# A change to a kernel

A Trainium2 kernel in raw Bass. Each change is traced through the code before it is run; then its result is given, and at the end why.

## The inputs

From the reference program:

~~~python
D_MODEL = 2048
BATCH = 1
SEQ = 256
DEPTH = 1
DEC_BATCH = 8
DEC_SEQ = 4
PAST_LEN = 2048
PAGE_SIZE = 128
MIX_WIDTH = D_MODEL
MLSTM_WIDTH = MIX_WIDTH // 2
MLSTM_HEADS = 4
MLSTM_HEAD_DIM = MLSTM_WIDTH // MLSTM_HEADS
MLSTM_CHUNK = 64
SSM_WIDTH = MIX_WIDTH - MLSTM_WIDTH
SSM_GROUP = 16
SSM_GROUPS = SSM_WIDTH // SSM_GROUP
SSM_STATE = 64
PLE_DIM = 256
PEER_HEADS = 8
PEER_KEYS = 128
PEER_EXPERTS = PEER_KEYS * PEER_KEYS
PEER_TOPK = 16
PEER_KEY_DIM = 128
PEER_BLOCK = 128
EPS = 1e-6
OFF_Q = 0
OFF_K = OFF_Q + MLSTM_WIDTH
OFF_V = OFF_K + MLSTM_WIDTH
OFF_O = OFF_V + MLSTM_WIDTH
OFF_I = OFF_O + MLSTM_WIDTH
OFF_F = OFF_I + MLSTM_HEADS
OFF_U = OFF_F + MLSTM_HEADS
IN_COLS = OFF_U + SSM_WIDTH
kernel_name = 'hymba_mlstm_s5_peer_decode_step'
~~~

The reference program's inputs, by name, type and shape:

~~~text
x_prompt: float32 [1, 256, 2048]
x_sample: float32 [8, 4, 2048]
state_mlstm_C: float32 [1, 8, 4, 256, 256]
state_mlstm_n: float32 [1, 8, 4, 256]
state_mlstm_m: float32 [1, 8, 4]
state_ssm_re: float32 [1, 8, 64, 64]
state_ssm_im: float32 [1, 8, 64, 64]
p_prompt: float32 [1, 1, 256, 256]
p_sample: float32 [1, 8, 4, 256]
norm_mix: float32 [1, 2048]
w_in: float32 [1, 2048, 5128]
b_igate: float32 [1, 4]
b_fgate: float32 [1, 4]
mlstm_norm: float32 [1, 1024]
ssm_A_re: float32 [1, 64, 64]
ssm_A_im: float32 [1, 64, 64]
ssm_B_re: float32 [1, 64, 64, 16]
ssm_B_im: float32 [1, 64, 64, 16]
ssm_C_re: float32 [1, 64, 16, 64]
ssm_C_im: float32 [1, 64, 16, 64]
ssm_D: float32 [1, 64, 16]
ssm_log_dt: float32 [1, 64]
w_glu: float32 [1, 1024, 1024]
b_glu: float32 [1, 1024]
w_out: float32 [1, 2048, 2048]
norm_ffn: float32 [1, 2048]
peer_w_q: float32 [1, 2048, 1024]
peer_keys: float32 [1, 8, 2, 128, 64]
peer_u: float32 [1, 16384, 2048]
peer_v: float32 [1, 16384, 2048]
norm_ple: float32 [1, 2048]
w_ple_gate: float32 [1, 2048, 2048]
w_ple_proj: float32 [1, 256, 2048]
norm_final: float32 [2048]
~~~

## The kernel

This version passes the check below. Parts that the changes do not touch are left out, as marked.

~~~python
from contextlib import ExitStack
import math
# ... lines 3 to 8 stand in the diff
AX = mybir.AxisListType
P = 128
D = 2048
KD = D // P
TP, NB, NS = 256, 8, 4
TS = NB * NS
T = TP + TS
TOK = [(0, 128), (128, 128), (256, TS)]
H, DH = 4, 256
MW = H * DH
G, SP_, GC = 64, 64, 16
NJ = G * SP_ // P
CH = 16
NCH = TP // CH
PH, PK, TK = 8, 128, 16
PLE = 256
EPS = 1e-6
WB = 256
# ... lines 27 to 29 left out
O_Z = 2 * NJ * T
O_U = O_Z + 32 * T
O_MIX = O_U + 8 * T
O_EX = O_MIX + 16 * T
# ... lines 34 to 42 stand in the diff
    def do(self, ins, sem=None):
        s = self.chain if sem is None else sem
        ins.then_inc(s, 1)
        self.n[s.name] = self.n.get(s.name, 0) + 1
        self.open[s.name] = s
    def settle(self):
        for name, s in self.open.items():
            n = self.n[name]
            if self.per is not None:
                i, per = self.per
                self.eng.wait_ge(s, i * per.get(name, 0) + n)
            else:
                self.eng.wait_ge(s, n)
        self.open = {}
    def loop(self, i, per):
        self.per, self.at = (i, per), dict(self.n)
    def leave(self, trips):
        per = self.per[1]
        for name, n in self.n.items():
            assert n - self.at.get(name, 0) == per.get(name, 0), (name, n - self.at.get(name, 0))
            self.n[name] = self.at.get(name, 0) + trips * per.get(name, 0)
        self.per = None
def build(nc, ins, outs):
# ... lines 66 to 79 stand in the diff
        ones = sb("ones", [P, P])
        iota = sb("iota", [P, P])
        gv = sb("gv", [P, 88])
        rstd = sb("rstd", [P, T])
        rs = sb("rs", [P, T])
        gel = sb("gel", [P, 2, T])
# ... lines 86 to 90 left out
        par = ex3[:, 0, 200:208]
# ... lines 92 to 97 stand in the diff
            if len(shape) == 2:
                ap = ap.rearrange("p (a b) -> p a b", b=shape[1])
            elif len(shape) == 3:
                ap = ap.rearrange("p (a b c) -> p a b c", b=shape[1], c=shape[2])
            return ap
# ... lines 103 to 105 left out
        zT = wk(O_Z, 32, T)
        uT = wk(O_U, 8, T)
        mix = wk(O_MIX, 16, T)
# ... lines 109 to 125 left out
        ds = bass.ds
# ... lines 127 to 135 left out
        def pe_linear(pe, name, rhs):
            base, nb, kt = STREAM[name]
            def blk(i, s, first):
                pe.wait_ge(sem(f"w_in{s}"), 16 * (base // 2 + 1) + i * 16)
                for c in range(2):
                    if not first:
                        pe.wait_ge(sem("mm_freed"), i * 4 + (2 * base + 2 * s + c - 3))
                    for k in range(kt):
                        m = pe.matmul(ps[2 * s + c][:, 0:T],
                                      ring[:, s, k * WB + c * P:k * WB + (c + 1) * P], rhs[:, k, :],
                                      start=(k == 0), stop=(k == kt - 1))
                    m.then_inc(sem("mm_done"), 1)
            i0 = 0
            if base == 0:
                blk(0, 0, True)
                blk(0, 1, True)
                i0 = 1
            with pe.Fori(i0, nb // 2) as i:
                blk(i, 0, False)
                blk(i, 1, False)
        def act_norm(act, n):
            for q in range(4):
                o_act.do(act.activation(nT[:, 4 * q:4 * q + 4, :], hT[:, 4 * q:4 * q + 4, :], ACT.Square),
# ... lines 159 to 172 stand in the diff
            o.settle()
            o.do(v.tensor_tensor(t, r, r, ALU.mult))
            o.settle()
            o.do(v.scalar_tensor_tensor(t, t, -0.5, x, ALU.mult, ALU.mult))
# ... lines 177 to 182 stand in the diff
            Ar, Ai, dre, th, mag, sn, sh, k, c, t, are, aim, fre, fim = R[:14]
# ... lines 184 to 325 left out
        CR = [wk(4096 * i, NB, 2, DH) for i in range(2)]
# ... lines 327 to 342 left out
        hb, hsq = r4[:, 0:2, :], r4[:, 2:4, :]
# ... lines 344 to 402 left out
            pe.wait_ge(sem("mm_freed"), 2 * (STREAM["glu"][0] + 4))
# ... lines 404 to 493 left out
        def act_mlstm(act, o):
# ... lines 495 to 507 left out
            for g in range(12):
                arr, rest = divmod(g, 6)
                i, half = divmod(rest, 2)
# ... lines 511 to 519 left out
            for h in range(H):
# ... lines 521 to 530 left out
                o.do(act.activation(hsq, hb, ACT.Square), sem("hsq_done"))
                act.wait_ge(sem("hms_ready"), h + 1)
# ... lines 533 to 538 stand in the diff
            v.wait_ge(sem("ml_in"), 32)
# ... lines 540 to 554 left out
            first = r4[:, :, TP:T:NS]
# ... lines 556 to 577 left out
            for i in range(3):
                for h in range(H):
                    n = TOK[i][1]
                    a = ktok[0:n, i, h * DH:(h + 1) * DH]
# ... lines 582 to 587 stand in the diff
                if h >= 2:
                    v.wait_ge(sem("num_done"), 2 * (h - 1))
                for i, (lo, hi, t0) in enumerate(((0, 256, 0), (256, 384, 128), (384, 416, TP))):
                    n = TOK[i][1]
                    o.do(v.tensor_scalar(S[0:n, lo:hi], r5[0:n, h, t0:t0 + hi - lo], cols[0:n, 4 * i + h:4 * i + h + 1],
                                         0.0, ALU.subtract, ALU.max), sem("sarg_ready") if i == 2 else None)
# ... lines 594 to 623 left out
                for b in range(NB):
                    v.wait_ge(sem("cn_done"), NB * h + b + 1)
                    cs = CR[h % 2][:, b].rearrange("p a b -> p (a b)")
# ... lines 627 to 631 left out
                o.do(v.tensor_tensor(ncol[:, 1:9, h, :], ntmp, ps[5][:, 2:18].rearrange("p (a b) -> p a b", b=2),
                                     ALU.add), sem("nc_read"))
                v.wait_ge(sem("hss_done"), h + 1)
                o.do(v.tensor_scalar(rs[:], ps[1][:, 0:T], 1.0 / DH, EPS, ALU.mult, ALU.add), sem("hms_ready"))
                v.wait_ge(sem("hsd_ready"), h + 1)
                newton(v, o, rstd[:], rs[:], r7[:, 0, :])
                for e in range(2):
                    o.do(v.scalar_tensor_tensor(hb[:, e, :], hb[:, e, :], gv[:, 64 + 2 * h + e:65 + 2 * h + e], rstd[:],
                                                ALU.mult, ALU.mult))
# ... lines 641 to 648 stand in the diff
        scr = wk(4352, 3, 16 * PK)
        tv = wk(10496, 16, TK)
        ti = work[:, 10752:11008].bitcast(U32).rearrange("p (a b) -> p a b", b=TK)
# ... lines 652 to 659 left out
        gsum = wk(17152, 2, PH)
# ... lines 661 to 697 stand in the diff
            for g in range(2):
                for j in range(4):
                    h = 4 * g + j
                    m = pe.transpose(ps[4 + g][:, j * P:(j + 1) * P], keyn[:, 2 * h:2 * h + 2, :].rearrange("p a b -> p (a b)"),
# ... lines 702 to 708 stand in the diff
# ... lines 709 to 731 left out
            with pe.Fori(1, NP_) as i:
# ... lines 733 to 797 stand in the diff
                     sem("key_copied"))
            for i, (t0, n) in enumerate(TOK):
                for b in range(4):
                    act.wait_ge(sem("scr_done"), 4 * i + b + 1)
                    dst = scr[0:n, i, :].rearrange("p (h c k) -> p h c k", c=2, k=PK)[:, 4 * (b // 2):4 * (b // 2) + 4, b % 2, :]
                    o.do(act.copy(dst, ps[b][0:n, 0:512].rearrange("p (h k) -> p h k", k=PK)), sem("scr_copied"))
# ... lines 804 to 809 left out
            for q in range(3):
                o.do(act.copy(ex3[:, q, :], ps[4 + q][:, 0:T]), sem("ex3_copied"))
            with act.Fori(0, NP_) as i:
                o.loop(i, {"g_copied": 2})
                for s in range(2):
                    act.wait_ge(sem("g_done"), i * 2 + (s + 1))
# ... lines 816 to 849 stand in the diff
                v.wait_ge(sem("scr_copied"), 4 * i + 4)
                s3 = scr[0:n, i, :].rearrange("p (a k) -> p a k", k=PK)
                o.settle()
                def best16(src, m, val, idx):
# ... lines 854 to 903 left out
            with v.Fori(1, NP_) as i:
# ... lines 905 to 907 left out
# ... lines 908 to 942 stand in the diff
# ... lines 943 to 946 left out
# ... lines 947 to 965 stand in the diff
# ... lines 966 to 968 left out
        def pe_tail(pe):
# ... lines 970 to 976 left out
# ... lines 977 to 992 stand in the diff
                        pe.wait_ge(sem("e_copied"), c - 1)
# ... lines 994 to 996 left out
# ... lines 997 to 1005 stand in the diff
# ... lines 1006 to 1009 left out
                for j in range(4):
# ... lines 1011 to 1037 stand in the diff
                i, q = divmod(g, 4)
                n = TOK[i][1]
# ... lines 1040 to 1057 stand in the diff
                n = TOK[i][1]
# ... lines 1059 to 1062 left out
        def _(sp):
            for i, (t0, n) in enumerate(TOK):
                src = ins["x_prompt"][0, t0:t0 + n, :] if i < 2 else ins["x_sample"].rearrange("b s d -> (b s) d")
                sp.dma_start(xin[0:n, i, :], src).then_inc(sem(f"x_in{i}"), 16)
            v = sem("vec_in")
            at = 0
# ... lines 1069 to 1076 left out
            def weights(name, src, c0):
                base, nb, kt = STREAM[name]
                w = src.rearrange("(k p) n -> p k n", p=P)
                first = 0
                if base == 0:
                    for s in range(2):
                        sp.dma_start(ring[:, s, 0:kt * WB].rearrange("p (k n) -> p k n", n=WB),
                                     w[:, :, c0 + s * WB:c0 + (s + 1) * WB]).then_inc(sem(f"w_in{s}"), 16)
                    first = 1
                with sp.Fori(first, nb // 2) as i:
                    for s in range(2):
                        sp.wait_ge(sem("mm_done"), i * 4 + 2 * (base + s) - 2)
                        sp.dma_start(ring[:, s, 0:kt * WB].rearrange("p (k n) -> p k n", n=WB),
                                     w[:, :, ds(i * (2 * WB) + (c0 + s * WB), WB)]).then_inc(sem(f"w_in{s}"), 16)
            w_in = ins["w_in"][0]
            s5 = sem("s5_in")
            for q, name in enumerate(AB):
                sp.dma_start(r32[0:NJ, q, :], ins[name][0].rearrange("(j g) p -> j (g p)", g=2)).then_inc(s5, 16)
            sp.dma_start(dtr[0:NJ, :], ins["ssm_log_dt"][0].rearrange("(j g) -> j g", g=2)).then_inc(s5, 16)
            for q, name in enumerate(("re", "im")):
                sp.dma_start(Bn[q], ins[f"ssm_B_{name}"][0].rearrange("(j g) p c -> (g p) j c", g=2)).then_inc(s5, 16)
                sp.dma_start(Cn[q], ins[f"ssm_C_{name}"][0].rearrange("(u r) c p -> (r c) u p", r=8)).then_inc(s5, 16)
# ... lines 1099 to 1102 left out
            weights("u", w_in, 4 * MW + 8)
# ... lines 1104 to 1111 stand in the diff
        def _(pool):
# ... lines 1113 to 1141 left out
        def _(pe):
# ... lines 1143 to 1157 left out
            pe.wait_ge(sem("n_ready"), KD)
# ... lines 1159 to 1191 left out
            pe.wait_ge(sem("mm_freed"), 8)
# ... lines 1193 to 1220 left out
            pe_linear(pe, "glu", uT)
# ... lines 1222 to 1231 stand in the diff
        def _(act):
            o_act.eng = act
# ... lines 1234 to 1247 left out
            def copy_tiles(name, dst, fn=None):
                base, nb, kt = STREAM[name]
                def one(i, b, peeled=False):
                    act.wait_ge(sem("mm_done"), i * 4 + (2 * base + b + 1))
                    src = ps[b][:, 0:T]
                    d = dst[:, b, :] if peeled else dst[:, ds(i * 4 + b, 1), :]
                    if not peeled:
                        src = src.unsqueeze(1)
                    o.do(act.copy(d, src), sem("mm_freed"))
# ... lines 1257 to 1269 left out
            for g in range(8):
                dst = [BT, CT][g // 4][(g // 2) % 2]
                half = g % 2
# ... lines 1273 to 1285 left out
            o.do(act.copy(sout[:, 2:6, :], ps[7][:, 0:512].rearrange("p (a b) -> p a b", b=P)), sem("sout_ready"))
            o.do(act.activation(zT[:, 24:32, :], zT[:, 24:32, :], ACT.Sigmoid), sem("og_ready"))
            base = STREAM["glu"][0]
            for c in range(8):
                act.wait_ge(sem("mm_done"), 2 * base + c + 1)
                if c >= 2:
                    act.wait_ge(sem("glu_ready"), c - 1)
# ... lines 1293 to 1300 stand in the diff
        def _(v):
# ... lines 1302 to 1318 left out
            for u in range(8):
                v.wait_ge(sem("y_done"), u + 1)
                o.do(v.scalar_tensor_tensor(uT[:, u, :], uT[:, u, :], gv[:, 80 + u:81 + u], ps[4 + u % 2][:, 0:T],
                                            ALU.mult, ALU.add), sem("y_sum"))
            base = STREAM["glu"][0]
            for c in range(8):
# ... lines 1325 to 1340 stand in the diff
        "p_prompt", "p_sample", "norm_mix", "w_in", "b_igate", "b_fgate", "mlstm_norm", "ssm_A_re", "ssm_A_im",
        "ssm_B_re", "ssm_B_im", "ssm_C_re", "ssm_C_im", "ssm_D", "ssm_log_dt", "w_glu", "b_glu", "w_out", "norm_ffn",
# ... lines 1343 to 1346 left out
def kernel(**inputs):
# ... lines 1348 to 1351 left out
    arrays, ins = {}, {}
    for name in _INS:
        a = np.ascontiguousarray(inputs[name])
        arrays[f"in_{name}"] = a
        ins[name] = nc.dram_tensor(f"in_{name}", a.shape, mybir.dt.from_np(a.dtype), kind="ExternalInput").ap()
# ... lines 1357 to 1360 left out
~~~

## The check

Each version is built for the chip and then run in the instruction-level simulator with its race detector on. The run must end, and the outputs must be finite and agree with the reference within bounds. A version can fail by a data race, a semaphore race, a deadlock, NaN or inf, wrong values, a read of memory that it has not written, or a refusal by the build. The simulator fills memory that was never written with NaN and refuses most reads of bytes that still belong to an earlier tile.

## Change 1, to the kernel above

~~~diff
--- before.py
+++ after.py
@@ -3,6 +3,7 @@
 import concourse.bass as bass
 from concourse import mybir
 F32 = mybir.dt.float32
+F32R = mybir.dt.float32r
 U32 = mybir.dt.uint32
 ALU = mybir.AluOpType
 ACT = mybir.ActivationFunctionType
@@ -34,9 +35,13 @@
 WORK = P * T
 assert O_EX + 8 * T == WORK
 STREAM, _n = {}, 0
-for _name, _blocks, _kt in (("u", 4, KD), ("z", 16, KD), ("glu", 4, 8), ("out", 8, KD), ("wq", 4, KD)):
+for _name, _blocks, _kt in (("u", 4, KD), ("z", 16, KD), ("glu", 4, 8)):
     STREAM[_name] = (_n, _blocks, _kt)
     _n += _blocks
+TRIPLE, _n = {}, 0
+for _name, _tiles in (("out", KD), ("wq", 8), ("U", PK), ("gate", KD)):
+    TRIPLE[_name] = (_n, _tiles)
+    _n += _tiles
 class Own:
     def __init__(self, eng, chain):
         self.eng, self.chain, self.n, self.open, self.per = eng, chain, {}, {}, None
@@ -66,14 +71,17 @@
     ctx = ExitStack()
     with ctx:
         def sb(name, shape, dt=F32):
-            return ctx.enter_context(nc.sbuf_tensor(name, shape, dt))
+            base = nc.sbuf_base
+            t = ctx.enter_context(nc.sbuf_tensor(name, shape, dt))
+            sb_at[name] = -(-base // 32) * 32
+            return t
+        sb_at = {}
         sems = {}
         def sem(name):
             if name not in sems:
                 sems[name] = ctx.enter_context(nc.semaphore(name))
             return sems[name]
-        hT = sb("hT", [P, KD, T])
-        nT = sb("nT", [P, KD, T])
+        low = sb("low", [P, 2 * KD * T])
         ring = sb("ring", [P, 2, 4096])
         work = sb("work", [P, WORK])
         ident = sb("ident", [P, P])
@@ -92,6 +100,23 @@
         gb8 = ex3[0:8, 0, 208:209]
         rows8 = ex3[0:8, 1, :]
         ps = [ctx.enter_context(nc.psum_tensor(f"ps{i}", [P, 512], F32)) for i in range(8)]
+        low_at, ring_at, work_at = sb_at["low"], sb_at["ring"], sb_at["work"]
+        def alias(name, at, *shape, dt=F32R):
+            return nc.alloc_sbuf_tensor_at(name, [P, *shape], dt, offset=at)[:]
+        hT = low[:, 0:KD * T].rearrange("p (k t) -> p k t", t=T)
+        nT = low[:, KD * T:2 * KD * T].rearrange("p (k t) -> p k t", t=T)
+        mix_h = alias("mix_h", work_at + 4 * (O_Z + 8 * T), KD, T)
+        mix_l = alias("mix_l", work_at + 4 * O_MIX, KD, T)
+        ffn_h = alias("ffn_h", low_at + 4 * KD * T, KD, T)
+        ffn_l = alias("ffn_l", low_at, KD, T)
+        ple_h = alias("ple_h", work_at + 4 * 24000, KD, T)
+        ple_l = alias("ple_l", work_at + 4 * (24000 + KD * T), KD, T)
+        natural = [ring[:, 0, 2048 * s:2048 * s + 2048] for s in range(2)]
+        part_h = alias("part_h", ring_at + 16384, 4, 512)
+        part_l = alias("part_l", ring_at + 16384 + 8192, 4, 512)
+        act_h = alias("act_h", low_at + 4 * KD * T, 2, T)
+        act_l = alias("act_l", low_at + 4 * KD * T + 8 * T, 2, T)
+        spill = nc.dram_tensor("spill", [P, KD * T], F32).ap()
         def wk(off, *shape):
             n = math.prod(shape)
             ap = work[:, off:off + n]
@@ -159,14 +184,31 @@
                          sem("sq_done"))
             act.wait_ge(sem("ms_ready"), n + 1)
             o_act.do(act.activation(rstd[:], rs[:], ACT.Sqrt), sem("sd_ready"))
-        def dve_norm(v, o, n):
+        def dve_norm(v, o, n, high=None, lo=None):
             v.wait_ge(sem("ss_done"), n + 1)
             o.do(v.tensor_scalar(rs[:], ps[7][:, 0:T], 1.0 / D, EPS, ALU.mult, ALU.add), sem("ms_ready"))
             v.wait_ge(sem("sd_ready"), n + 1)
             newton(v, o, rstd[:], rs[:], gel[:, 0, :])
+            if high is not None and n == 1:
+                v.wait_ge(sem("h_spilled"), 16)
+            def lower(k):
+                v.wait_ge(sem("n_high"), (n - 1) * KD + k + 1)
+                o.do(v.tensor_tensor(lo[:, k, :], gel[:, k % 2, :], high[:, k, :].bitcast(F32), ALU.subtract),
+                     sem("n_ready"))
             for k in range(KD):
-                o.do(v.scalar_tensor_tensor(nT[:, k, :], hT[:, k, :], gv[:, 16 * n + k:16 * n + k + 1], rstd[:],
-                                            ALU.mult, ALU.mult), sem("n_ready"))
+                to = nT[:, k, :] if high is None else gel[:, k % 2, :]
+                if high is not None and k >= 2:
+                    v.wait_ge(sem("n_ready"), n * KD + k - 1)
+                o.do(v.scalar_tensor_tensor(to, hT[:, k, :], gv[:, 16 * n + k:16 * n + k + 1], rstd[:],
+                                            ALU.mult, ALU.mult), sem("n_ready" if high is None else "n_full"))
+                if high is not None and k:
+                    lower(k - 1)
+            if high is not None:
+                lower(KD - 1)
+        def act_norm_high(act, o, n, high):
+            for k in range(KD):
+                act.wait_ge(sem("n_full"), (n - 1) * KD + k + 1)
+                o.do(act.copy(high[:, k, :], gel[:, k % 2, :]), sem("n_high"))
         def newton(v, o, r, x, t):
             o.settle()
             o.do(v.reciprocal(r, r))
@@ -177,6 +219,80 @@
             o.settle()
             o.do(v.scalar_tensor_tensor(r, t, 1.5, r, ALU.add, ALU.mult))
             o.settle()
+        def in_pairs(eng, name, quarter, evac, per=None, o=None):
+            base, n = TRIPLE[name]
+            ev = evac or (lambda i, c, s: None)
+            lead = 1 if base == 0 else 0
+            quarter(0, 0, 0, 0 if base == 0 else 9)
+            if lead:
+                quarter(0, 1, 1, 1)
+                ev(0, 0, 0)
+                quarter(0, 2, 0, 9)
+                ev(0, 1, 1)
+            with eng.Fori(lead, n // 2 - 1) as i:
+                if o is not None:
+                    o.loop(i, per)
+                quarter(i, 1, 1, 9)
+                ev(i, 0, 0)
+                quarter(i, 2, 0, 9)
+                ev(i, 1, 1)
+                if o is not None:
+                    o.leave(n // 2 - 1 - lead)
+            e = n // 2 - 1
+            quarter(e, 1, 1, 9)
+            ev(e, 0, 0)
+            ev(e, 1, 1)
+        def tiles(sp, name, src):
+            base, n = TRIPLE[name]
+            lead = 0
+            if base == 0:
+                sp.wait_ge(sem("mm_done"), 2 * (STREAM["glu"][0] + STREAM["glu"][1]))
+                for s in range(2):
+                    sp.dma_start(natural[s].rearrange("p (k n) -> p k n", n=P), src(0, s)).then_inc(sem(f"nat_in{s}"), 16)
+                lead = 1
+            with sp.Fori(lead, n // 2) as i:
+                for s in range(2):
+                    sp.wait_ge(sem("low_done"), i * 8 + 4 * (base + s - 1))
+                    sp.dma_start(natural[s].rearrange("p (k n) -> p k n", n=P), src(i, s)).then_inc(sem(f"nat_in{s}"), 16)
+        def three(pe, bank, slot, k, rhs_h, rhs_l, start, stop):
+            j = (k % 4) * P
+            w_h, w_l = part_h[:, slot, j:j + P], part_l[:, slot, j:j + P]
+            pe.matmul(bank, w_h, rhs_h, start=start, stop=False)
+            pe.matmul(bank, w_h, rhs_l, start=False, stop=False)
+            return pe.matmul(bank, w_l, rhs_h, start=False, stop=stop)
+        def pe_quarter(pe, name, i, c, s, q, head, rhs_h, rhs_l):
+            base, _ = TRIPLE[name]
+            pe.wait_ge(sem("low_done"), i * 8 + (4 * (base + c) + q + 1))
+            if q == 0 and head > 1:
+                pe.wait_ge(sem("tile_freed"), i * 2 + (base + c - 1))
+            for k in range(4 * q, 4 * q + 4):
+                m = three(pe, ps[4 + s][:, 0:T], q, k, rhs_h[:, k, :], rhs_l[:, k, :], k == 0, k == KD - 1)
+            m.then_inc(sem("q_used"), 1)
+        def pe_triple(pe, name, rhs_h, rhs_l):
+            def quarter(i, c, s, head):
+                for q in range(4):
+                    pe_quarter(pe, name, i, c, s, q, head, rhs_h, rhs_l)
+            in_pairs(pe, name, quarter, None)
+        def high_parts(act, o, name, evac, per):
+            base, _ = TRIPLE[name]
+            def quarter(i, c, s, head):
+                act.wait_ge(sem(f"nat_in{s}"), i * 16 + 16 * ((base + c) // 2 + 1))
+                for q in range(4):
+                    if head > 0:
+                        act.wait_ge(sem("q_used"), i * 8 + (4 * (base + c) + q - 3))
+                    o.do(act.copy(part_h[:, q, :], natural[s][:, 512 * q:512 * q + 512]), sem("high_done"))
+            in_pairs(act, name, quarter, evac, {"high_done": 8, **per}, o)
+            o.open = {}
+        def low_parts(v, o, name, bank, evac, per):
+            base, _ = TRIPLE[name]
+            def quarter(i, c, s, head):
+                for q in range(4):
+                    v.wait_ge(sem("high_done"), i * 8 + (4 * (base + c) + q + 1))
+                    src = natural[s][:, 512 * q:512 * q + 512] if bank is None else bank(q)
+                    o.do(v.tensor_tensor(part_l[:, q, :], src, part_h[:, q, :].bitcast(F32), ALU.subtract),
+                         sem("low_done"))
+            in_pairs(v, name, quarter, evac, {"low_done": 8, **per}, o)
+            o.open = {}
         o_act = Own(None, sem("act_own"))
         def dve_s5_setup(v, o):
             R = [r32[0:NJ, q, :] for q in range(16)]
@@ -533,6 +649,13 @@
                 o.do(act.activation(rstd[:], rs[:], ACT.Sqrt), sem("hsd_ready"))
             act.wait_ge(sem("nrow_done"), 1)
             o.do(act.copy(nrow[0:72, :], ps[5][0:72, 0:P]), sem("nrow_copied"))
+        def split_mix(v, o, c0, n, name):
+            o.settle()
+            for c in range(c0, c0 + n):
+                o.do(v.tensor_copy(mix_h[:, c, :], mix[:, c, :]))
+            o.settle()
+            for c in range(c0, c0 + n):
+                o.do(v.tensor_tensor(mix_l[:, c, :], mix[:, c, :], mix_h[:, c, :].bitcast(F32), ALU.subtract), sem(name))
         def dve_mlstm(v, o):
             v.wait_ge(sem("mm_done"), 2 * (STREAM["z"][0] + STREAM["z"][1]))
             v.wait_ge(sem("ln_ready"), 1)
@@ -582,6 +705,7 @@
                     s = sem("col_copied") if (i, h) == (0, 0) else sem("kw_ready") if (i, h) == (2, H - 1) else None
                     o.do(v.tensor_scalar(a, a, cols[0:n, 12 + 4 * i + h:13 + 4 * i + h], DH ** -0.5, ALU.mult, ALU.mult), s)
             o.settle()
+            split_mix(v, o, 8, 8, "ys_split")
             v.wait_ge(sem("n0_copied"), 1)
             for h in range(H):
                 S, hs = S_[h % 2], h % 2
@@ -641,8 +765,8 @@
                 o.settle()
                 v.wait_ge(sem("og_ready"), 1)
                 for e in range(2):
-                    o.do(v.tensor_tensor(mix[:, 2 * h + e, :], hb[:, e, :], zT[:, 24 + 2 * h + e, :], ALU.mult),
-                         sem("hm_ready"))
+                    o.do(v.tensor_tensor(mix[:, 2 * h + e, :], hb[:, e, :], zT[:, 24 + 2 * h + e, :], ALU.mult))
+                split_mix(v, o, 2 * h, 2, "hm_ready")
         qpT = wk(0, 8, T)
         keyn = wk(2304, 16, 64)
         keyT = wk(3328, PH, PK)
@@ -661,37 +785,39 @@
         dense = wk(0, P, T)
         ohA = [ring[:, 1, 512 * s:512 * s + 512].rearrange("p (a b) -> p a b", b=P) for s in range(2)]
         ohB = [ring[:, 1, 1024 + 512 * s:1536 + 512 * s].rearrange("p (a b) -> p a b", b=P) for s in range(2)]
-        uN = [ring[:, 0, 2048 * s:2048 * s + 2048] for s in range(2)]
-        uX = [ring[:, 1, 2048 * s:2048 * s + 2048] for s in range(2)]
-        vR = [ring[:, s // 2, 2048 * (s % 2):2048 * (s % 2) + 2048] for s in range(4)]
         u_v = ins["peer_u"][0].rearrange("(a b) d -> a b d", b=PK)
         v_v = ins["peer_v"][0].rearrange("(a b) d -> a b d", b=PK)
-        WQ_END = 2 * sum(STREAM["wq"][:2])
+        WQ_END = sum(TRIPLE["wq"])
+        UB = TRIPLE["U"][0]
+        vh = alias("v_high", ring_at + 16384, 2, 1024)
+        vl = alias("v_low", ring_at + 16384 + 8192, 2, 1024)
         NP_ = 36
         def sp_peer(sp):
-            sp.wait_ge(sem("mm_done"), 2 * STREAM["wq"][0])
+            sp.wait_ge(sem("q_used"), 4 * KD)
             sp.dma_start(keyn, ins["peer_keys"][0].rearrange("h c k d -> k (h c) d")).then_inc(sem("key_in"), 16)
-            sp.wait_ge(sem("mm_done"), WQ_END)
+            sp.wait_ge(sem("low_done"), 4 * WQ_END)
             for s in range(2):
-                sp.dma_start(uN[s], u_v[:, s, :]).then_inc(sem(f"u_in{s}"), 16)
+                sp.dma_start(natural[s], u_v[:, s, :]).then_inc(sem(f"nat_in{s}"), 16)
             with sp.Fori(1, PK // 2) as i:
                 for s in range(2):
-                    sp.wait_ge(sem("ut_done"), i * 8 + (4 * s - 4))
-                    sp.dma_start(uN[s], u_v[:, ds(i * 2 + s, 1), :].rearrange("a b d -> a (b d)")).then_inc(
-                        sem(f"u_in{s}"), 16)
-            sp.wait_ge(sem("d_done"), PK)
+                    sp.wait_ge(sem("turned"), i * 8 + (4 * s - 4))
+                    sp.dma_start(natural[s], u_v[:, ds(i * 2 + s, 1), :].rearrange("a b d -> a (b d)")).then_inc(
+                        sem(f"nat_in{s}"), 16)
+            sp.wait_ge(sem("turned"), 4 * PK)
             for half in range(2):
                 cs = slice(half * 1024, half * 1024 + 1024)
                 first = 0
                 if half == 0:
-                    for s in range(4):
-                        sp.dma_start(vR[s].rearrange("p (a b) -> p a b", a=2), v_v[:, 2 * s:2 * s + 2, cs]).then_inc(
+                    for s in range(2):
+                        sp.dma_start(natural[s].rearrange("p (a b) -> p a b", a=2), v_v[:, 2 * s:2 * s + 2, cs]).then_inc(
                             sem(f"v_in{s}"), 16)
+                    sp.wait_ge(sem("q_used"), 4 * (UB + PK))
+                    sp.dma_start(low[:, 0:KD * T], spill).then_inc(sem("h_back"), 16)
                     first = 1
-                with sp.Fori(first, 16) as i:
-                    for s in range(4):
-                        sp.wait_ge(sem("v_done"), i * 4 + (64 * half + s - 3))
-                        sp.dma_start(vR[s].rearrange("p (a b) -> p a b", a=2), v_v[:, ds(i * 8 + 2 * s, 2), cs]).then_inc(
+                with sp.Fori(first, 32) as i:
+                    for s in range(2):
+                        sp.wait_ge(sem("vl_done"), i * 4 + (128 * half + 2 * s - 2))
+                        sp.dma_start(natural[s].rearrange("p (a b) -> p a b", a=2), v_v[:, ds(i * 4 + 2 * s, 2), cs]).then_inc(
                             sem(f"v_in{s}"), 16)
         def pe_peer(pe):
             pe.wait_ge(sem("key_in"), 16)
@@ -702,7 +828,7 @@
                                      ident[:])
                 m.then_inc(sem("key_done"), 1)
             pe.wait_ge(sem("key_copied"), 2)
-            pe.wait_ge(sem("mm_freed"), WQ_END)
+            pe.wait_ge(sem("tile_freed"), WQ_END)
             for i, (t0, n) in enumerate(TOK):
                 for g in range(2):
                     if i:
@@ -733,65 +859,53 @@
                 for s in range(2):
                     spread(i, s, False)
             pe.wait_ge(sem("g_copied"), 2 * NP_)
-            def turn(n2, s, off, first):
-                pe.wait_ge(sem(f"u_in{s}"), n2 * 16 + 16)
+            def turn(i, c, s, q, first=False):
+                if q == 0:
+                    pe.wait_ge(sem(f"nat_in{s}"), i * 16 + 16 * ((UB + c) // 2 + 1))
+                if not first:
+                    pe.wait_ge(sem("low_done"), i * 8 + (4 * (UB + c) + q - 3))
+                for j in range(4):
+                    k = 4 * q + j
+                    m = pe.transpose(ps[q][:, j * P:(j + 1) * P], natural[s][:, k * P:(k + 1) * P], ident[:])
+                m.then_inc(sem("turned"), 1)
+            def dots(i, c, s, last=False):
                 for q in range(4):
-                    if not first:
-                        pe.wait_ge(sem(f"ut_copied{q % 2}"), n2 * 4 + (2 * s - 2 + q // 2 + 1))
-                    for j in range(4):
-                        k = 4 * q + j
-                        m = pe.transpose(ps[q][:, j * P:(j + 1) * P], uN[s][:, k * P:(k + 1) * P], ident[:])
-                    m.then_inc(sem("ut_done"), 1)
-            def dots(n2, s, first):
-                for q in range(2):
-                    pe.wait_ge(sem(f"ut_copied{q}"), n2 * 4 + (2 * s + 2))
-                if not first:
-                    pe.wait_ge(sem("gelu_done"), n2 * 2 + (s - 1))
-                for k in range(KD):
-                    m = pe.matmul(ps[4 + s][:, 0:T], uX[s][:, k * P:(k + 1) * P], nT[:, k, :],
-                                  start=(k == 0), stop=(k == KD - 1))
-                m.then_inc(sem("d_done"), 1)
-            turn(0, 0, 0, True)
-            turn(0, 1, 0, False)
-            dots(0, 0, True)
-            turn(1, 0, 0, False)
-            dots(0, 1, True)
-            with pe.Fori(1, PK // 2 - 1) as i:
-                turn(i, 1, 0, False)
-                dots(i, 0, False)
-                turn(i + 1, 0, 0, False)
-                dots(i, 1, False)
-            e = PK // 2 - 1
-            turn(e, 1, 0, False)
-            dots(e, 0, False)
-            dots(e, 1, False)
-            pe.wait_ge(sem("act_ready"), PK)
-            pe.wait_ge(sem("gelu_done"), PK)
+                    if q < 2:
+                        turn(i, c, s, q + 2)
+                    elif not last:
+                        turn(i, c + 1, 1 - s, q - 2)
+                    pe_quarter(pe, "U", i, c, s, q, 9, ffn_h, ffn_l)
+            turn(0, 0, 0, 0, True)
+            turn(0, 0, 0, 1, True)
+            with pe.Fori(0, PK // 2 - 1) as i:
+                dots(i, 0, 0)
+                dots(i, 1, 1)
+            dots(PK // 2 - 1, 0, 0)
+            dots(PK // 2 - 1, 1, 1, True)
+            pe.wait_ge(sem("tile_freed"), UB + PK)
             for half in range(2):
                 if half:
                     pe.wait_ge(sem("pv_added"), 8)
-                def four(i, kind):
-                    for s in range(4):
-                        pe.wait_ge(sem(f"v_in{s}"), i * 16 + (256 * half + 16))
-                        for b in range(2):
-                            for c in range(8):
-                                m = pe.matmul(ps[c][:, 0:T], vR[s][:, b * 1024 + c * P:b * 1024 + (c + 1) * P],
-                                              work[:, ds(i * (8 * T) + (2 * s + b) * T, T)],
-                                              start=(kind == 0 and s == 0 and b == 0),
-                                              stop=(kind == 2 and s == 3 and b == 1))
+                def pair(i, kind):
+                    for s in range(2):
+                        pe.wait_ge(sem("vl_done"), i * 2 + (128 * half + s + 1))
+                        pe.wait_ge(sem("al_done"), i * 2 + (128 * half + s + 1))
+                        st_, sp_ = kind == 0 and s == 0, kind == 2 and s == 1
+                        for c in range(8):
+                            w_h, w_l = vh[:, s, c * P:(c + 1) * P], vl[:, s, c * P:(c + 1) * P]
+                            pe.matmul(ps[c][:, 0:T], w_h, act_h[:, s, :], start=st_, stop=False)
+                            pe.matmul(ps[c][:, 0:T], w_h, act_l[:, s, :], start=False, stop=False)
+                            m = pe.matmul(ps[c][:, 0:T], w_l, act_h[:, s, :], start=False, stop=sp_)
                         m.then_inc(sem("v_done"), 1)
-                four(0, 0)
-                with pe.Fori(1, 15) as i:
-                    four(i, 1)
-                four(15, 2)
+                pair(0, 0)
+                with pe.Fori(1, PK // 2 - 1) as i:
+                    pair(i, 1)
+                pair(PK // 2 - 1, 2)
         def act_peer(act, o):
-            base, nb, _k = STREAM["wq"]
-            with act.Fori(0, nb // 2) as i:
-                o.loop(i, {"mm_freed": 4})
-                for b in range(4):
-                    act.wait_ge(sem("mm_done"), i * 4 + (2 * base + b + 1))
-                    o.do(act.copy(qpT[:, ds(i * 4 + b, 1), :], ps[b][:, 0:T].unsqueeze(1)), sem("mm_freed"))
-                o.leave(nb // 2)
+            def copy_q(i, c, s):
+                act.wait_ge(sem("q_used"), i * 8 + 4 * (TRIPLE["wq"][0] + c + 1))
+                o.do(act.copy(work[:, ds(i * (2 * T) + c * T, T)], ps[4 + s][:, 0:T]), sem("tile_freed"))
+            high_parts(act, o, "wq", copy_q, {"tile_freed": 2})
             for g in range(2):
                 act.wait_ge(sem("key_done"), g + 1)
                 o.do(act.copy(keyT[:, 4 * g:4 * g + 4, :], ps[4 + g][:, 0:512].rearrange("p (a b) -> p a b", b=P)),
@@ -816,34 +930,36 @@
                     o.do(act.copy(dense[:, :, ds(i * 8 + 4 * s, 4)], ps[s][:, 0:512].rearrange("p (t k) -> p k t", k=P)),
                          sem("g_copied"))
                 o.leave(NP_)
-            def turned(i, s, first):
-                if not first:
-                    act.wait_ge(sem("d_done"), i * 2 + (s - 1))
-                for q in (0, 2):
-                    act.wait_ge(sem("ut_done"), i * 8 + (4 * s + q + 1))
-                    o.do(act.copy(uX[s][:, 512 * q:512 * q + 512], ps[q][:, 0:512]), sem("ut_copied0"))
-            def gelu(i, s, first):
-                act.wait_ge(sem("d_done"), i * 2 + (s + 1))
-                if not first:
-                    act.wait_ge(sem("act_ready"), i * 2 + (s - 1))
+            def high(i, c, s, head):
+                for q in range(4):
+                    act.wait_ge(sem("turned"), i * 8 + (4 * c + q + 1))
+                    act.wait_ge(sem("q_used"), i * 8 + (4 * (UB + c) + q - 3))
+                    o.do(act.copy(part_h[:, q, :], ps[q][:, 0:512]), sem("high_done"))
+            def gelu(i, c, s):
+                act.wait_ge(sem("q_used"), i * 8 + 4 * (UB + c + 1))
+                act.wait_ge(sem("tile_freed"), i * 2 + (UB + c - 1))
                 o.do(act.activation(gel[:, s, :], ps[4 + s][:, 0:T], ACT.Gelu_apprx_tanh), sem("gelu_done"))
-            turned(0, 0, True)
-            turned(0, 1, True)
-            gelu(0, 0, True)
-            turned(1, 0, False)
-            gelu(0, 1, True)
-            with act.Fori(1, PK // 2 - 1) as i:
-                o.loop(i, {"ut_copied0": 4, "gelu_done": 2})
-                turned(i, 1, False)
-                gelu(i, 0, False)
-                turned(i + 1, 0, False)
-                gelu(i, 1, False)
-                o.leave(PK // 2 - 2)
-            e = PK // 2 - 1
-            turned(e, 1, False)
-            gelu(e, 0, False)
-            gelu(e, 1, False)
+            in_pairs(act, "U", high, gelu, {"high_done": 8, "gelu_done": 2}, o)
             o.open = {}
+            act.wait_ge(sem("q_used"), 4 * (UB + PK))
+            act.wait_ge(sem("tile_freed"), UB + PK)
+            for half in range(2):
+                def four(i, head):
+                    for s in range(4):
+                        if s % 2 == 0:
+                            act.wait_ge(sem(f"v_in{s // 2}"), i * 16 + (16 * 32 * half + 16))
+                        if not (head and s < 2):
+                            act.wait_ge(sem("v_done"), i * 4 + (128 * half + s - 1))
+                        o.do(act.copy(vh[:, s % 2, :], natural[s // 2][:, 1024 * (s % 2):1024 * (s % 2) + 1024]),
+                             sem("vh_done"))
+                        o.do(act.copy(act_h[:, s % 2, :], work[:, ds(i * (4 * T) + s * T, T)]), sem("ah_done"))
+                if half == 0:
+                    four(0, True)
+                with act.Fori(1 - half, 32) as i:
+                    o.loop(i, {"vh_done": 4, "ah_done": 4})
+                    four(i, False)
+                    o.leave(31 + half)
+                o.open = {}
         def dve_peer(v, o):
             hr = "p (h r) -> p h r"
             for i, (t0, n) in enumerate(TOK):
@@ -908,35 +1024,28 @@
                 o.leave(NP_ - 1)
             o.open = {}
             v.wait_ge(sem("g_copied"), 2 * NP_)
-            def turned(i, s, first):
-                if not first:
-                    v.wait_ge(sem("d_done"), i * 2 + (s - 1))
-                for q in (1, 3):
-                    v.wait_ge(sem("ut_done"), i * 8 + (4 * s + q + 1))
-                    o.do(v.tensor_copy(uX[s][:, 512 * q:512 * q + 512], ps[q][:, 0:512]), sem("ut_copied1"))
-            def gate(i, s):
-                v.wait_ge(sem("gelu_done"), i * 2 + (s + 1))
-                a = work[:, ds(i * (2 * T) + s * T, T)]
-                o.do(v.tensor_tensor(a, a, gel[:, s, :], ALU.mult), sem("act_ready"))
-            turned(0, 0, True)
-            turned(0, 1, True)
-            gate(0, 0)
-            turned(1, 0, False)
-            gate(0, 1)
-            with v.Fori(1, PK // 2 - 1) as i:
-                o.loop(i, {"ut_copied1": 4, "act_ready": 2})
-                turned(i, 1, False)
-                gate(i, 0)
-                turned(i + 1, 0, False)
-                gate(i, 1)
-                o.leave(PK // 2 - 2)
-            e = PK // 2 - 1
-            turned(e, 1, False)
-            gate(e, 0)
-            gate(e, 1)
-            o.open = {}
+            def gate(i, c, s):
+                v.wait_ge(sem("gelu_done"), i * 2 + (c + 1))
+                a = work[:, ds(i * (2 * T) + c * T, T)]
+                o.do(v.tensor_tensor(a, a, gel[:, s, :], ALU.mult), sem("tile_freed"))
+            low_parts(v, o, "U", lambda q: ps[q][:, 0:512], gate, {"tile_freed": 2})
             for half in range(2):
-                v.wait_ge(sem("v_done"), 64 * (half + 1))
+                def four(i):
+                    for s in range(4):
+                        v.wait_ge(sem("vh_done"), i * 4 + (128 * half + s + 1))
+                        o.do(v.tensor_tensor(vl[:, s % 2, :], natural[s // 2][:, 1024 * (s % 2):1024 * (s % 2) + 1024],
+                                             vh[:, s % 2, :].bitcast(F32), ALU.subtract), sem("vl_done"))
+                        v.wait_ge(sem("ah_done"), i * 4 + (128 * half + s + 1))
+                        o.do(v.tensor_tensor(act_l[:, s % 2, :], work[:, ds(i * (4 * T) + s * T, T)],
+                                             act_h[:, s % 2, :].bitcast(F32), ALU.subtract), sem("al_done"))
+                with v.Fori(0, 32) as i:
+                    o.loop(i, {"vl_done": 4, "al_done": 4})
+                    four(i)
+                    o.leave(32)
+                o.open = {}
+                v.wait_ge(sem("v_done"), 128 * (half + 1))
+                if half == 0:
+                    v.wait_ge(sem("h_back"), 16)
                 for c in range(8):
                     h = hT[:, 8 * half + c, :]
                     o.do(v.tensor_tensor(h, h, ps[c][:, 0:T], ALU.add), sem("pv_added"))
@@ -947,19 +1056,19 @@
         yout = wk(8192, 3, D)
         def sp_tail(sp):
             w = ins["w_ple_gate"][0].rearrange("(k p) n -> p k n", p=P)
-            sp.wait_ge(sem("v_done"), 128)
+            sp.wait_ge(sem("v_done"), 256)
             for i, (t0, n) in enumerate(TOK):
                 src = ins["p_prompt"][0, 0, t0:t0 + n, :] if i < 2 else ins["p_sample"][0].rearrange("b s d -> (b s) d")
                 sp.dma_start(pN[0:n, i, :], src).then_inc(sem("p_in"), 16)
             for s in range(2):
-                sp.dma_start(ring[:, s, :].rearrange("p (k n) -> p k n", n=WB), w[:, :, s * WB:(s + 1) * WB]).then_inc(
-                    sem(f"pw_in{s}"), 16)
+                sp.dma_start(natural[s].rearrange("p (k n) -> p k n", n=P), w[:, :, s * P:(s + 1) * P]).then_inc(
+                    sem(f"nat_in{s}"), 16)
             sp.dma_start(proj, ins["w_ple_proj"][0].rearrange("(k p) n -> p k n", p=P)).then_inc(sem("proj_in"), 16)
-            with sp.Fori(1, 4) as i:
+            with sp.Fori(1, KD // 2) as i:
                 for s in range(2):
-                    sp.wait_ge(sem("gate_mm"), i * 4 + (2 * s - 2))
-                    sp.dma_start(ring[:, s, :].rearrange("p (k n) -> p k n", n=WB),
-                                 w[:, :, ds(i * (2 * WB) + s * WB, WB)]).then_inc(sem(f"pw_in{s}"), 16)
+                    sp.wait_ge(sem("low_done"), i * 8 + 4 * (TRIPLE["gate"][0] + s - 1))
+                    sp.dma_start(natural[s].rearrange("p (k n) -> p k n", n=P), w[:, :, ds(i * 256 + s * P, P)]).then_inc(
+                        sem(f"nat_in{s}"), 16)
             for i, (t0, n) in enumerate(TOK):
                 dst = outs[0][0, t0:t0 + n, :] if i < 2 else outs[1].rearrange("b s d -> (b s) d")
                 for q in range(2):
@@ -977,16 +1086,6 @@
             pe.wait_ge(sem("pt_copied"), 1)
             pe.wait_ge(sem("n_ready"), 3 * KD)
             pe.wait_ge(sem("proj_in"), 16)
-            def pair(i, first):
-                for s in range(2):
-                    pe.wait_ge(sem(f"pw_in{s}"), i * 16 + 16)
-                    for c in range(2):
-                        if not first:
-                            pe.wait_ge(sem("sig_done"), i * 4 + (2 * s + c - 3))
-                        for k in range(KD):
-                            m = pe.matmul(ps[2 * s + c][:, 0:T], ring[:, s, k * WB + c * P:k * WB + (c + 1) * P],
-                                          nT[:, k, :], start=(k == 0), stop=(k == KD - 1))
-                        m.then_inc(sem("gate_mm"), 1)
             def embed(c8):
                 for c in range(2 * c8, 2 * c8 + 2):
                     if c >= 2:
@@ -997,9 +1096,8 @@
                     m.then_inc(sem("e_done"), 1)
             for c8 in range(8):
                 embed(c8)
-            pair(0, True)
-            with pe.Fori(1, 4) as i:
-                pair(i, False)
+            pe.wait_ge(sem("e_copied"), KD)
+            pe_triple(pe, "gate", ple_h, ple_l)
             pe_norm(pe, 3)
             pe.wait_ge(sem("n_ready"), 4 * KD)
             for g in range(12):
@@ -1011,27 +1109,23 @@
                     m = pe.transpose(ps[g % 4][0:n, j * P:(j + 1) * P], nT[:, 4 * q + j, t0:t0 + n], ident[:])
                 m.then_inc(sem("yt_done"), 1)
         eT = wk(14336, KD, T)
+        sg = wk(19000, 2, T)
         def act_tail(act, o):
             act.wait_ge(sem("pt_done"), 1)
             for c in range(2):
                 o.do(act.copy(pT[:, c, :], ps[c][:, 0:T]), sem("pt_copied") if c else None)
             act.wait_ge(sem("pv_added"), 16)
             act_norm(act, 2)
+            act_norm_high(act, o, 2, ple_h)
             for c in range(KD):
                 act.wait_ge(sem("e_done"), c + 1)
                 o.do(act.copy(eT[:, c, :], ps[4 + c % 2][:, 0:T]), sem("e_copied"))
-            def sig(i, first):
-                for b in range(4):
-                    act.wait_ge(sem("gate_mm"), i * 4 + (b + 1))
-                    if not (first and b < 2):
-                        act.wait_ge(sem("gate_used"), i * 4 + (b - 1))
-                    o.do(act.activation(gel[:, b % 2, :], ps[b][:, 0:T], ACT.Sigmoid), sem("sig_done"))
+            def sig(i, c, s):
+                b = TRIPLE["gate"][0]
+                act.wait_ge(sem("q_used"), i * 8 + 4 * (b + c + 1))
+                o.do(act.activation(sg[:, s, :], ps[4 + s][:, 0:T], ACT.Sigmoid), sem("sig_done"))
             o.open = {}
-            sig(0, True)
-            with act.Fori(1, 4) as i:
-                o.loop(i, {"sig_done": 4})
-                sig(i, False)
-                o.leave(3)
+            high_parts(act, o, "gate", sig, {"sig_done": 2})
             act.wait_ge(sem("h_added"), KD)
             act_norm(act, 3)
             for g in range(0, 12, 2):
@@ -1040,18 +1134,18 @@
                 act.wait_ge(sem("yt_done"), g + 1)
                 o.do(act.copy(yout[0:n, i, 512 * q:512 * q + 512], ps[g % 4][0:n, 0:512]), sem("y_out0"))
         def dve_tail(v, o):
-            dve_norm(v, o, 2)
+            dve_norm(v, o, 2, ple_h, ple_l)
             v.wait_ge(sem("e_copied"), KD)
-            with v.Fori(0, 4) as i:
-                o.loop(i, {"gate_used": 4, "h_added": 4})
-                for b in range(4):
-                    v.wait_ge(sem("sig_done"), i * 4 + (b + 1))
-                    e = eT[:, ds(i * 4 + b, 1), :]
-                    h = hT[:, ds(i * 4 + b, 1), :]
-                    o.do(v.tensor_tensor(e, e, gel[:, b % 2:b % 2 + 1, :], ALU.mult), sem("gate_used"))
-                    o.settle()
-                    o.do(v.tensor_tensor(h, h, e, ALU.add), sem("h_added"))
-                o.leave(4)
+            def gated(i, c, s):
+                v.wait_ge(sem("sig_done"), i * 2 + (c + 1))
+                e = work[:, ds(i * (2 * T) + (14336 + c * T), T)]
+                h = low[:, ds(i * (2 * T) + c * T, T)]
+                o.do(v.tensor_tensor(e, e, sg[:, s, :], ALU.mult), sem("tile_freed"))
+                o.settle()
+                o.do(v.tensor_tensor(h, h, e, ALU.add), sem("h_added"))
+            low_parts(v, o, "gate", None, gated, {"tile_freed": 2, "h_added": 2})
+            o.open = {}
+            v.wait_ge(sem("h_added"), KD)
             dve_norm(v, o, 3)
             for g in range(1, 12, 2):
                 i, q = divmod(g, 4)
@@ -1104,8 +1198,10 @@
             weights("z", w_in, 0)
             weights("glu", ins["w_glu"][0], 0)
             sp_mlstm(sp)
-            weights("out", ins["w_out"][0], 0)
-            weights("wq", ins["peer_w_q"][0], 0)
+            tiles(sp, "out", lambda i, c: ins["w_out"][0].rearrange("(k p) n -> p k n", p=P)[:, :, ds(i * 256 + c * P, P)])
+            sp.wait_ge(sem("tile_freed"), KD)
+            sp.dma_start(spill, low[:, 0:KD * T]).then_inc(sem("h_spilled"), 16)
+            tiles(sp, "wq", lambda i, c: ins["peer_w_q"][0].rearrange("(k p) n -> p k n", p=P)[:, :, ds(i * 256 + c * P, P)])
             sp_peer(sp)
             sp_tail(sp)
         @block.gpsimd
@@ -1222,10 +1318,11 @@
             pe_mlstm(pe)
             pe.wait_ge(sem("glu_ready"), 8)
             pe.wait_ge(sem("hm_ready"), 2 * H)
-            pe_linear(pe, "out", mix)
+            pe.wait_ge(sem("ys_split"), 8)
+            pe_triple(pe, "out", mix_h, mix_l)
             pe_norm(pe, 1)
             pe.wait_ge(sem("n_ready"), 2 * KD)
-            pe_linear(pe, "wq", nT)
+            pe_triple(pe, "wq", ffn_h, ffn_l)
             pe_peer(pe)
             pe_tail(pe)
         @block.scalar
@@ -1293,8 +1390,10 @@
                 o.do(act.activation(gel[:, c % 2, :], ps[c % 4][:, 0:T], ACT.Sigmoid, bias=gv[:, 72 + c:73 + c]),
                      sem("mm_freed"))
             act_mlstm(act, o)
-            act.wait_ge(sem("mm_freed"), 2 * (STREAM["out"][0] + STREAM["out"][1]))
+            high_parts(act, o, "out", None, {})
+            act.wait_ge(sem("tile_freed"), KD)
             act_norm(act, 1)
+            act_norm_high(act, o, 1, ffn_h)
             act_peer(act, o)
             act_tail(act, o)
         @block.vector
@@ -1325,16 +1424,13 @@
                 v.wait_ge(sem("mm_freed"), 2 * base + c + 1)
                 o.do(v.tensor_tensor(mix[:, 8 + c, :], uT[:, c, :], gel[:, c % 2, :], ALU.mult), sem("glu_ready"))
             dve_mlstm(v, o)
-            base, nb, _k = STREAM["out"]
-            with v.Fori(0, nb // 2) as i:
-                o.loop(i, {"mm_freed": 4})
-                for b in range(4):
-                    v.wait_ge(sem("mm_done"), i * 4 + (2 * base + b + 1))
-                    h = hT[:, ds(i * 4 + b, 1), :]
-                    o.do(v.tensor_tensor(h, h, ps[b][:, 0:T].unsqueeze(1), ALU.add), sem("mm_freed"))
-                o.leave(nb // 2)
-            o.settle()
-            dve_norm(v, o, 1)
+            def add(i, c, s):
+                v.wait_ge(sem("q_used"), i * 8 + (4 * c + 4))
+                h = low[:, ds(i * (2 * T) + c * T, T)]
+                o.do(v.tensor_tensor(h, h, ps[4 + s][:, 0:T], ALU.add), sem("tile_freed"))
+            low_parts(v, o, "out", None, add, {"tile_freed": 2})
+            o.settle()
+            dve_norm(v, o, 1, ffn_h, ffn_l)
             dve_peer(v, o)
             dve_tail(v, o)
 _INS = ["x_prompt", "x_sample", "state_mlstm_C", "state_mlstm_n", "state_mlstm_m", "state_ssm_re", "state_ssm_im",
~~~

### Trace

1. The diff, hunk by hunk.
 - `F32R` is added; "out" and "wq" leave `STREAM`; `TRIPLE` gives bases out 0, wq 16, U 24, gate 152.
 - `low` replaces `hT` and `nT`. Float32r aliases are laid over `work`, `low` and ring slot 1; `natural` is ring slot 0; `spill` is DRAM.
 - `dve_norm` gains a high/low split (`n_full`, `n_high`, `n_ready`, `gel`).
 - `in_pairs`, `tiles`, `three`, `pe_quarter`, `high_parts` and `low_parts` use banks `ps[4+s]` and `nat_in`, `high_done`, `low_done`, `q_used`, `tile_freed`.
 - `split_mix` is added and runs inside mLSTM.
 - The peer phase's SP, PE, ACT and DVE streams are rewritten. The key transposes stay on `ps[4 + g]`.
 - In the tail, the gate product moves to `ps[4+s]`, `sg` and `ple_h/l`.
 - The main streams swap their calls.

2. Aliases. T=288 and KD*T=4608. O_Z=18432, O_U=27648, O_MIX=29952. `mix_h` covers words 20736..25344, which is zT tiles 8 to 23 (k and v); the output gate tiles 24 to 31 start at 25344. `mix_l` is in place over `mix`. Head h's split writes k tiles of the same head at its end. `split_mix(v, o, 8, 8, ...)` overwrites the v tiles before the head loop; whether the v transposes have been waited for by then stands in left-out lines. PE reads `mix_h` only after `hm_ready` 8 and `ys_split` 8. The printed lines show no fault here.

3. `in_pairs` by hand for "out", n=16. Lead: tiles 0, 1, 2. Loop i=1 does 3 and 4, i=6 does 13 and 14, the end does 15. Base nonzero: tile 0, then i=0 does 1 and 2, and so on. `o.loop` expects 8 of `high_done` or `low_done`, two quarters of 4, and `leave` gets n//2-1-lead trips. Counts agree.

4. Does a part slot get overwritten while PE reads it? ACT waits `q_used >= i*8 + 4*(base+c)+q-3`; for tile 1, q=0 that is 1, the first quarter of tile 0. DVE waits `high_done` for the same quarter, so it follows that wait. The wait covers both copies.

5. The norm split. Full(k) writes `gel[k%2]` after `n_ready >= n*KD+k-1`, so lower(k-2) is over, and lower(k-2) waited for the ACT copy. `ffn_l` overwrites `hT` only after `h_spilled` 16, and the spill waits `tile_freed` 16. `h_back` comes after `q_used` 608, the last read of `ffn_l`. Ordered.

6. Bank reuse inside the stream. `pe_quarter` waits `tile_freed >= i*2 + base+c-1`. For wq's last tile, c=7 globally 23, on `ps[5]`, this is 22: sixteen "out" tiles and wq tiles 0 to 5. Thus wq tile 6, in `ps[4]`, need not be freed when tile 7 starts, nor when it ends.

7. What does PE do after that tile? `pe_triple(pe, "wq", ...)` is followed at once by `pe_peer`: `pe.wait_ge(sem("key_in"), 16)`, then `for g in range(2)` with `pe.transpose(ps[4 + g][:, j * P:(j + 1) * P], ...)`. The line `pe.wait_ge(sem("tile_freed"), WQ_END)` stands after those transposes and after `key_copied` 2. Formerly wq used `ps[0]` to `ps[3]`, so banks 4 and 5 were idle and the late wait was enough.

8. Does `key_in` close it? SP issues the key load after `q_used >= 64`, the end of "out". Nothing in that wait concerns wq's copies. SP reaches it after `tiles("wq")`, whose last wait is at i=3, s=1: `low_done >= 24 + 4*16 = 88`, the low parts through global tile 21. That is well before tile 23's copy, so `key_in` carries no order against the last evacuations.

9. Does an ACT line close it? `copy_q` for tile 7 waits `q_used >= 96`, the last wq matmul, and only then reads `ps[5][:, 0:T]`, incrementing `tile_freed`. The g=0 and g=1 transposes follow that same matmul on PE with no wait on `tile_freed` between them. The g=0 transposes write `ps[4]`, whose tile-6 copy also needs only `q_used` 92 to start. ACT's `key_copied` copies follow, but they wait for the transposes and not the reverse. So on every schedule the `ps[5]` read by ACT and the g=1 write by PE have no order between them. The Trainium skill's PSUM page says a TensorE write and a ScalarE read on one bank and quadrant at once is a collision, with no arbitration. This is a data race on `ps[5]`, and likely on `ps[4]`.

10. The tail has a second one. `gated` increments `tile_freed` on `e`, calls `o.settle()`, then reads `e`. DVE's own printed counts are 16 + 128 = 144, while the semaphore already stands at 152 with ACT's 8 wq increments. The first settle asks for about 145 and passes at once, so the product need not have landed. The VectorE page of the Trainium skill says the drain does not make such a same-engine read safe. An unseen seed for `o.n` could alter this count, but this site comes much later anyway.

11. V phase, briefly. ACT waits `v_done >= i*4 + s - 1` before reusing `vh[s%2]`; at i=1, s=0 that is 3, the pair two slots back. SP's reload at i=1, s=0 waits `vl_done` 2, after both subtractions from `natural[0]`. Both hold.

12. Weighing. No circular wait appeared in the counts, and the operands are legal as far as printed. The first fault met is the key transposes into banks 4 and 5 ahead of the wait for wq's evacuation, unordered on every schedule. The gate settle ranks second. The forecast is a data race reported on PSUM at the start of the peer phase.

Verdict before the run: it fails with a data race (chance of passing: 4 in 100).

### Result

The version deadlocked.

~~~text
DeadlockException: Deadlock detected!
simulate(): machine quiescent with 6 timeline(s) still parked — deadlock:
  Core 0: DVE waits for ACT, ACT waits for PE, PE waits for DVE.
  The program has branches, so an instruction said to be still to come may never run.
  Core 0: DVE is stuck at I-5567 (EventSemaphore, just before kernel.py:972): scr_copied (Sem199) is 0 and must be >= 4. ACT I-4064 (TensorCopy, kernel.py:917) would add 1, but comes 31 instructions after I-3996, where ACT is stuck; 11 more instructions would add to it.
  Core 0: ACT is stuck at I-3996 (TensorCopy, kernel.py:283): q_used (Sem128) is 64 and must be >= 65. PE I-2047 (Matmult, kernel.py:262) would add 1, but comes 12 instructions after I-2035, where PE is stuck; 47 more instructions would add to it.
  Core 0: PE is stuck at I-2035 (EventSemaphore, just before kernel.py:260): low_done (Sem125) is 64 and must be >= 65. DVE I-6235 (TensorTensor, kernel.py:292) would add 1, but comes 468 instructions after I-5567, where DVE is stuck; 31 more instructions would add to it.
  Core 0: PL is stuck at I-6700 (EventSemaphore, just after kernel.py:1236): barrier_Pool_Activation_PE_DVE_SP_gather (Sem96) is 0 and must be >= 4. SP I-6697 (Drain, just after kernel.py:1076) would add 1, but comes 64 instructions after I-6712, where SP is stuck; 3 more instructions would add to it.
  ... the rest is left out
~~~

## Trying a fix

The message gives a ring: DVE waits for `scr_copied` 4, ACT for `q_used` 65, PE for `low_done` 65. The "out" stream gives 16*4 = 64 of each count, so PE and ACT stand in wq's first tiles. ACT runs `high_parts(act, o, "wq", copy_q, ...)` and PE `pe_triple(pe, "wq", ffn_h, ffn_l)`, but DVE goes from `dve_norm(v, o, 1, ffn_h, ffn_l)` straight to `dve_peer(v, o)`. The change left out wq's `low_parts`; the next `low_done` named, I-6235, belongs to "U", behind DVE's wait. The message is cut after Pool. The repair has to supply wq's 32 low parts, before `dve_peer`, since its scores need them. The faults of steps 7 to 10 are mended too: the `tile_freed` wait goes before the key transposes, and `gated` waits for the global count.

~~~diff
--- before.py
+++ after.py
@@ -822,4 +822,5 @@
         def pe_peer(pe):
             pe.wait_ge(sem("key_in"), 16)
+            pe.wait_ge(sem("tile_freed"), WQ_END)
             for g in range(2):
                 for j in range(4):
@@ -829,5 +830,4 @@
                 m.then_inc(sem("key_done"), 1)
             pe.wait_ge(sem("key_copied"), 2)
-            pe.wait_ge(sem("tile_freed"), WQ_END)
             for i, (t0, n) in enumerate(TOK):
                 for g in range(2):
@@ -1142,5 +1142,5 @@
                 h = low[:, ds(i * (2 * T) + c * T, T)]
                 o.do(v.tensor_tensor(e, e, sg[:, s, :], ALU.mult), sem("tile_freed"))
-                o.settle()
+                v.wait_ge(sem("tile_freed"), i * 2 + (TRIPLE["gate"][0] + c + 1))
                 o.do(v.tensor_tensor(h, h, e, ALU.add), sem("h_added"))
             low_parts(v, o, "gate", None, gated, {"tile_freed": 2, "h_added": 2})
@@ -1432,4 +1432,5 @@
             o.settle()
             dve_norm(v, o, 1, ffn_h, ffn_l)
+            low_parts(v, o, "wq", None, None, {})
             dve_peer(v, o)
             dve_tail(v, o)
~~~

DVE now raises `low_done` from 64 to 96, the count that SP, PE and the "U" stream already assume, so the ring opens. The earlier `tile_freed` 24 wait needs only ACT's wq copies, which come before its key copies, so it adds no ring. In `gated` the count 152 + 2*i + c + 1 is exact. The risk is a fault in the peer or tail phases that the deadlock hid, or in left-out lines; the recounted waits there agree. Chance of passing: 72 in 100.

The patched version passed the check.

The run bears out that wq's `low_parts` opens the ring: the other three hunks lie behind the waits where PE and DVE were parked and cannot open it. The hunks for steps 7 to 10 were not tested alone, and the patched version was not run on a chip. "64 of each count" holds for `q_used` and `low_done`, not `scr_copied`, which was 0. The earlier `tile_freed` wait keeps the key transposes behind wq's last evacuations. Whether `ps[0]` and `ps[1]` would be free for them and their copies rests partly on left-out lines.

## Why change 1 failed

The rule comes from code arithmetic: a count shared by several streams stays in step with their bases only if, for every stream that the bases count, some engine makes the call that raises it. Before the change the wq stream had no call on DVE, which only supplied its normalised input: PE read the weights from `ring`, and ACT alone evacuated the banks. The inserted call also writes the `part_l` data, so it is more than a count. A chip would hang too: the Trainium skill's page on hangs lists unsatisfiable semaphore waits as a usual cause.

The trace in hindsight. Step 3's "Counts agree" is true of the trips inside a call, but no step asked whether each engine makes the call. Step 4 holds for "out", where its example lies. Step 8 computed `low_done` 88 without asking who raises the count above 64. Looking for the "wq" call in the DVE main stream and in `dve_peer` was enough to see the fault. Step 12's "No circular wait appeared in the counts" is therefore false, and so is its ranking: the run stops before any key transpose. The verdict had the failure right and its kind wrong.

The unordered `ps[4 + g]` transposes of steps 7 to 9 hold by the code once "wq" has its low parts, but the failing version never reaches them. The weak settle of step 10 also holds on the printed counts, 144 against 152. Neither was run by itself; the patched version closes both, with the earlier `tile_freed` wait and with a wait on the full `tile_freed` count, 153 for the first tile.

To carry over. When a matmul stream is turned into a several-engine pipeline with shared running counts, list for each named stream the call on every engine that raises one of its counts, and check that each semaphore reaches the next stream's base before tracing bank reuse.
